# A change to a kernel

A Trainium2 kernel in Tile for eight cores. Each change is traced through the code before it is run; then its result is given, and at the end why.

## The inputs

From the reference program:

~~~python
D_MODEL = 2048
BATCH = 1
SEQ = 512
DEPTH = 1
HEAD_DIM = 64
FOX_HEADS = 8
SWA_HEADS = 8
SWA_KV_HEADS = 2
MOBA_HEADS = 8
FOX_WIDTH = FOX_HEADS * HEAD_DIM
SWA_WIDTH = SWA_HEADS * HEAD_DIM
SWA_KV_WIDTH = SWA_KV_HEADS * HEAD_DIM
MOBA_WIDTH = MOBA_HEADS * HEAD_DIM
Q_BLOCK = 128
SWA_WINDOW = 128
MOBA_BLOCK = 256
MOBA_TOPK = 3
MOBA_Q_CHUNK = 64
DEEPNORM_ALPHA = (2.0 * DEPTH) ** 0.25
DEEPNORM_BETA = (8.0 * DEPTH) ** -0.25
LN_EPS = 1e-5
FORGET_BIAS_INIT = 2.0
NEG_INF = -1e30
IN_SEGMENTS = (
    ("fox_q", FOX_WIDTH), ("fox_k", FOX_WIDTH), ("fox_v", FOX_WIDTH), ("fox_z", FOX_WIDTH), ("fox_f", FOX_HEADS),
    ("swa_q", SWA_WIDTH), ("swa_k", SWA_KV_WIDTH), ("swa_v", SWA_KV_WIDTH), ("swa_z", SWA_WIDTH),
    ("moba_q", MOBA_WIDTH), ("moba_k", MOBA_WIDTH), ("moba_v", MOBA_WIDTH), ("moba_z", MOBA_WIDTH),
    ("gate_fox", D_MODEL), ("gate_swa", D_MODEL), ("gate_moba", D_MODEL),
)
N_IN = sum(size for _, size in IN_SEGMENTS)
def setup_float32(seed: int = 0) -> dict:
    key = jax.random.key(0)
    ks = jax.random.split(key, 11)
    f32 = jnp.float32
    x = jax.random.normal(ks[0], (BATCH, SEQ, D_MODEL), f32)
    col_scale = jnp.concatenate([jnp.full((size,), DEEPNORM_BETA if name.endswith("_v") else 1.0, f32)
                                 for name, size in IN_SEGMENTS])
    forget_offset = jnp.concatenate([jnp.full((size,), FORGET_BIAS_INIT if name == "fox_f" else 0.0, f32)
                                     for name, size in IN_SEGMENTS])
    w_in = jax.random.normal(ks[1], (DEPTH, D_MODEL, N_IN), f32) * (D_MODEL ** -0.5) * col_scale
    b_in = 0.02 * jax.random.normal(ks[2], (DEPTH, N_IN), f32) + forget_offset
    swa_sinks = 0.5 * jax.random.normal(ks[3], (DEPTH, SWA_HEADS), f32)
    w_branch_fox = jax.random.normal(ks[4], (DEPTH, FOX_WIDTH, D_MODEL), f32) * (FOX_WIDTH ** -0.5) * DEEPNORM_BETA
    w_branch_swa = jax.random.normal(ks[5], (DEPTH, SWA_WIDTH, D_MODEL), f32) * (SWA_WIDTH ** -0.5) * DEEPNORM_BETA
    w_branch_moba = jax.random.normal(ks[6], (DEPTH, MOBA_WIDTH, D_MODEL), f32) * (MOBA_WIDTH ** -0.5) * DEEPNORM_BETA
    w_out = jax.random.normal(ks[7], (DEPTH, D_MODEL, D_MODEL), f32) * (D_MODEL ** -0.5) * DEEPNORM_BETA
    ln_gain = 1.0 + 0.02 * jax.random.normal(ks[8], (DEPTH, D_MODEL), f32)
    ln_bias = 0.02 * jax.random.normal(ks[9], (DEPTH, D_MODEL), f32)
    return {"x": x, "w_in": w_in, "b_in": b_in, "swa_sinks": swa_sinks,
            "w_branch_fox": w_branch_fox, "w_branch_swa": w_branch_swa, "w_branch_moba": w_branch_moba,
            "w_out": w_out, "ln_gain": ln_gain, "ln_bias": ln_bias}
def setup_float32(seed=0):
    import zlib
    import numpy as np
    out = dict(_drawn_inputs(seed))
    spreads = {}
    factors = {'b_in': 3.101,
     'swa_sinks': 8.0,
     'w_branch_swa': 3.345,
     'w_branch_moba': 2.983,
     'ln_gain': 8.207,
     'ln_bias': 7.974,
     'w_branch_fox': 5.018}
    for name, (base, spread) in spreads.items():
        noise = np.random.default_rng([zlib.crc32(name.encode()), seed]).standard_normal(out[name].shape)
        drawn = base * np.exp(spread * noise) if base else spread * noise
        out[name] = __import__('jax').numpy.asarray(drawn.astype(out[name].dtype))
    for name, factor in factors.items():
        out[name] = (out[name] * factor).astype(out[name].dtype)
    return out
def setup_inputs():
    return {k: jnp.asarray(v).astype(jnp.bfloat16) for k, v in setup_float32(0).items()}
~~~

## The kernel

This version passes the check below.

~~~python
import numpy as np
import concourse.bass as bass
from concourse import mybir
F32 = mybir.dt.float32
BF = mybir.dt.bfloat16
A = mybir.AluOpType
AF = mybir.ActivationFunctionType
D = 2048
S = 512
NK = 16
ALPHA = 2.0 ** 0.25
EPS = 1e-5
NEG = -1e30
GROUPS = [list(range(8))]
def input_shard_spec():
    return {}
def kernel(tc, ins, outs):
    nc = tc.nc
    x = ins["x"][0]
    w = ins["w_in"][0]
    b_in = ins["b_in"]
    out = outs[0][0]
    wkp = w.rearrange("(k p) n -> p k n", p=128)
    per_core = np.zeros((8, 8), np.float32)
    for c in range(8):
        per_core[c, 0] = 2.0 ** -(c + 1)
        per_core[c, 1] = NEG if c % 4 == 0 else 0.0
        per_core[c, 2:6] = [2.0 ** -(4 * (c // 4) + i + 1) for i in range(4)]
    per_core = nc.inline_tensor(per_core, name="per_core_tab")
    with tc.sbuf_pool(name="sb", bufs=1) as sb, tc.psum_pool(name="ps", bufs=1) as psp:
        BUFS = {"g": 2, "t": 3, "x": 2, "o": 1}
        def ps(tag, shape=(128, 512), dt=F32, name="bank"):
            return psp.tile(list(shape), dt, tag=tag, name=name, bufs=BUFS[tag])
        xs = [sb.tile([128, 4, 512], BF, name=f"xs{c}", tag=f"xs{c}") for c in range(4)]
        xT = sb.tile([128, NK, 128 + S], BF, name="xT")
        W = sb.tile([128, NK, 3, 2, 64], BF, name="W", tag="big16")
        Wvf = sb.tile([128, NK, 129], BF, name="Wvf")
        Wsq = [sb.tile([128, 4, 2, 256], BF, name=f"Wsq{c}", tag=f"wsq{c}") for c in range(4)]
        Wkv = sb.tile([128, NK, 128], BF, name="Wkv")
        Wg = sb.tile([128, NK, 3, 256], BF, name="Wg")
        Wb = sb.tile([128, 8, 256], BF, name="Wb")
        Wbs = sb.tile([128, 4, 256], BF, name="Wbs")
        Wo = sb.tile([128, 2, D], BF, name="Wo")
        xv = x.rearrange("(t p) d -> p t d", p=128)
        def load_x(c, h, eng):
            cs = slice((c * 2 + h) * 256, (c * 2 + h + 1) * 256)
            eng.dma_start(out=xs[c][:, :, h * 256:h * 256 + 256], in_=xv[:, :, cs])
        load_x(0, 0, nc.sync)
        load_x(0, 1, nc.scalar)
        pid = nc.partition_id()
        grp = pid // 4
        blk_n = pid % 4
        ident = sb.tile([128, 128], BF, name="ident")
        nc.gpsimd.memset(ident[:], 0.0)
        nc.gpsimd.affine_select(out=ident[:], in_=ident[:], compare_op=A.not_equal, fill=1.0, base=0,
                                pattern=[[-1, 128]], channel_multiplier=1)
        wfox = w[:, 0:2048].rearrange("(k p) (g h d) -> p k g h d", p=128, g=4, h=8)
        wmob = w[:, 3336:5384].rearrange("(k p) (g h d) -> p k g h d", p=128, g=4, h=8)
        me = bass.ds(pid, 1)
        wgv = w[:, 5384:11528].rearrange("(k p) (g n) -> p k g n", p=128, g=3)
        cs = bass.ds(pid * 256, 256)
        def load_gate(g, n=2):
            for c in range(n):
                ks = slice(c * (NK // n), (c + 1) * (NK // n))
                nc.sync.dma_start(out=Wg[:, ks, g], in_=wgv[:, ks, g, cs])
        for c in range(4):
            ks = slice(c * 4, c * 4 + 4)
            if c:
                load_x(c, 0, nc.sync)
                load_x(c, 1, nc.scalar)
            nc.sync.dma_start(out=Wg[:, ks, 0], in_=wgv[:, ks, 0, cs])
            for i, g in enumerate((0, 1, 3)):
                nc.sync.dma_start(out=W[:, ks, i, 0, :], in_=wfox[:, ks, g, me, :])
                nc.scalar.dma_start(out=W[:, ks, i, 1, :], in_=wmob[:, ks, g, me, :])
        for c in range(2):
            ks = slice(c * 8, c * 8 + 8)
            nc.sync.dma_start(out=Wvf[:, ks, 0:64], in_=wfox[:, ks, 2, me, :])
            nc.scalar.dma_start(out=Wvf[:, ks, 64:128], in_=wmob[:, ks, 2, me, :])
        nc.sync.dma_start(out=Wvf[:, :, 128:129], in_=wkp[:, :, bass.ds(pid + 2048, 1)])
        g8 = sb.tile([8, 2, 256], BF, name="g8")
        for i, n in enumerate(("ln_gain", "ln_bias")):
            nc.gpsimd.dma_start(out=g8[:, i, :], in_=ins[n][0].rearrange("(c f) -> c f", c=8))
        spread = sb.tile([8, 128], BF, name="spread")
        nc.gpsimd.memset(spread[:], 0.0)
        sp3 = spread[:].rearrange("p (r c) -> p r c", c=8)
        nc.gpsimd.affine_select(out=sp3, in_=sp3, compare_op=A.not_equal, fill=1.0, base=0,
                                pattern=[[0, 16], [-1, 8]], channel_multiplier=1)
        bT = sb.tile([128, 3], BF, name="bT")
        bv = sb.tile([128, 129], BF, name="bv")
        bsq = sb.tile([128, 2, 2], BF, name="bsq")
        bkv = sb.tile([128, 2], BF, name="bkv")
        bg = sb.tile([128, 3, 2], BF, name="bg")
        pc = sb.tile([128, 8], F32, name="pc")
        sk = sb.tile([128, 4], BF, name="sk")
        bcol = lambda off, n: b_in[0, bass.ds(off, n)].unsqueeze(1)
        brow = lambda off, n: b_in[0, bass.ds(off, n)].partition_broadcast(128)
        for i, (o0, o1) in enumerate([(0, 3336), (512, 3848), (1536, 4872)]):
            nc.gpsimd.dma_start(out=bT[0:64, i:i + 1], in_=bcol(pid * 64 + o0, 64))
            nc.gpsimd.dma_start(out=bT[64:128, i:i + 1], in_=bcol(pid * 64 + o1, 64))
        nc.gpsimd.dma_start(out=bv[:, 0:64], in_=brow(pid * 64 + 1024, 64))
        nc.gpsimd.dma_start(out=bv[:, 64:128], in_=brow(pid * 64 + 4360, 64))
        nc.gpsimd.dma_start(out=bv[:, 128:129], in_=brow(pid + 2048, 1))
        nc.gpsimd.dma_start(out=pc[:], in_=per_core[me, :].squeeze(0).partition_broadcast(128))
        for i, o in enumerate((2056, 2824)):
            nc.gpsimd.dma_start(out=bsq[:, i, :], in_=b_in[0, bass.ds(grp * 256 + o, 256)].rearrange("(m p) -> p m", p=128))
        nc.gpsimd.dma_start(out=bkv[0:64, 0:1], in_=bcol(grp * 64 + 2568, 64))
        nc.gpsimd.dma_start(out=bkv[64:128, 0:1], in_=bcol(grp * 64 + 2568, 64))
        nc.gpsimd.dma_start(out=bkv[64:128, 1:2], in_=bcol(grp * 64 + 2696, 64))
        nc.gpsimd.dma_start(out=sk[:], in_=ins["swa_sinks"][0, bass.ds(grp * 4, 4)].partition_broadcast(128))
        for g in range(3):
            nc.gpsimd.dma_start(out=bg[:, g, :], in_=b_in[0, bass.ds(pid * 256 + 5384 + g * 2048, 256)].rearrange("(m p) -> p m", p=128))
        for c in range(2):
            ks = slice(c * 8, c * 8 + 8)
            for c2 in (2 * c, 2 * c + 1):
                for i, o in enumerate((2056, 2824)):
                    nc.sync.dma_start(out=Wsq[c2][:, :, i, :], in_=wkp[:, c2 * 4:c2 * 4 + 4, bass.ds(grp * 256 + o, 256)])
            for i, o in enumerate((2568, 2696)):
                nc.sync.dma_start(out=Wkv[:, ks, i * 64:i * 64 + 64], in_=wkp[:, ks, bass.ds(grp * 64 + o, 64)])
        load_gate(2)
        load_gate(1)
        hd = "(h d) c -> d h c"
        nc.sync.dma_start(out=Wb[0:64], in_=ins["w_branch_fox"][0].rearrange(hd, d=64)[:, :, cs])
        nc.sync.dma_start(out=Wb[64:128], in_=ins["w_branch_moba"][0].rearrange(hd, d=64)[:, :, cs])
        nc.sync.dma_start(out=Wbs[:], in_=ins["w_branch_swa"][0].rearrange("(t p) c -> p t c", p=128)[:, :, cs])
        nc.sync.dma_start(out=Wo[:], in_=ins["w_out"][0, cs, :].rearrange("(m p) e -> p m e", p=128))
        xr = sb.tile([128, 4, 256], BF, name="xr")
        nc.sync.dma_start(out=xr[:], in_=x.flatten().rearrange("(b s p f) -> s p b f", b=4, s=8, p=128)[me].squeeze(0))
        gb = [sb.tile([128, 256], F32, name=f"gb{i}") for i in range(2)]
        qf = sb.tile([128, 512], BF, name="qf")
        qm = sb.tile([128, 512], BF, name="qm")
        Vf = sb.tile([128, 4, 128], BF, name="Vf")
        Vm = sb.tile([128, 4, 128], BF, name="Vm")
        sq = sb.tile([128, 4, 128], BF, name="sq")
        Vs = sb.tile([128, 2, 2, 128], BF, name="Vs")
        svT = sb.tile([128, 256], BF, name="svT")
        nc.gpsimd.memset(xT[:, :, 0:128], 0.0)
        nc.gpsimd.memset(qf[64:128], 0.0)
        nc.gpsimd.memset(qm[0:64], 0.0)
        nc.gpsimd.memset(Vf[:, :, 64:128], 0.0)
        nc.gpsimd.memset(Vm[:, :, 0:64], 0.0)
        nc.gpsimd.memset(sq[:], 0.0)
        nc.gpsimd.memset(Vs[:], 0.0)
        nc.gpsimd.memset(svT[0:64], 0.0)
        causneg = sb.tile([128, 128], BF, name="causneg")
        nc.gpsimd.memset(causneg[:], 0.0)
        nc.gpsimd.affine_select(out=causneg[:], in_=causneg[:], compare_op=A.is_ge, fill=NEG, base=0,
                                pattern=[[-1, 128]], channel_multiplier=1)
        tri = sb.tile([128, 512], BF, name="tri")
        nc.gpsimd.memset(tri[:], 8.0)
        nc.gpsimd.affine_select(out=tri[:], in_=tri[:], compare_op=A.is_ge, fill=0.0, base=0,
                                pattern=[[1, 512]], channel_multiplier=-1)
        mb = sb.tile([128, 512], F32, name="mb", tag="mb")
        nc.gpsimd.iota(mb[:], pattern=[[8, 512]], base=-8 * 384, channel_multiplier=-8, allow_small_or_imprecise_dtypes=True)
        sd = sb.tile([128, 256], F32, name="sd")
        nc.gpsimd.iota(sd[:], pattern=[[8, 256]], base=-8 * 128, channel_multiplier=-8, allow_small_or_imprecise_dtypes=True)
        smask = sb.tile([128, 256], F32, name="smask")
        nc.gpsimd.memset(smask[:], 0.0)
        nc.gpsimd.affine_select(out=smask[:], in_=smask[:], compare_op=A.is_ge, fill=NEG, base=128,
                                pattern=[[-1, 256]], channel_multiplier=1)
        nc.gpsimd.affine_select(out=smask[:], in_=smask[:], compare_op=A.is_gt, fill=NEG, base=0,
                                pattern=[[1, 256]], channel_multiplier=-1)
        nc.vector.tensor_scalar(out=mb[:], in0=mb[:], scalar1=pc[:, 0:1], scalar2=None, op0=A.mult)
        nc.gpsimd.affine_select(out=mb[:], in_=mb[:], compare_op=A.is_ge, fill=NEG, base=384,
                                pattern=[[-1, 512]], channel_multiplier=1)
        blk = sb.tile([128, 128], F32, name="blk")
        nc.gpsimd.memset(blk[:], -1.0 / D)
        blk3 = blk[:].rearrange("p (r c) -> p r c", c=8)
        nc.gpsimd.affine_select(out=blk3, in_=blk3, compare_op=A.is_ge, fill=0.0, base=0,
                                pattern=[[-8, 16], [0, 8]], channel_multiplier=1)
        nc.gpsimd.affine_select(out=blk3, in_=blk3, compare_op=A.is_ge, fill=0.0, base=7,
                                pattern=[[8, 16], [0, 8]], channel_multiplier=-1)
        one = sb.tile([128, 1], F32, name="one")
        nc.gpsimd.memset(one[:], 1.0)
        eps = sb.tile([128, 2], F32, name="eps")
        nc.gpsimd.memset(eps[:], EPS)
        ida = sb.tile([128, 2, 128], BF, name="ida")
        nc.gpsimd.tensor_scalar(out=ida[:, 0], in0=ident[:], scalar1=ALPHA, scalar2=None, op0=A.mult)
        nc.vector.scalar_tensor_tensor(out=ida[:, 1], in0=ident[:], scalar=ALPHA, in1=ida[:, 0], op0=A.mult, op1=A.subtract)
        bTf = sb.tile([128, 3], F32, name="bTf")
        bh = sb.tile([128, 9], F32, name="bh")
        tg = sb.tile([128, 3, 2, 512], F32, name="tg")
        T = [ps("t", name=f"T{i}") for i in range(3)]
        def flip(k):
            xp = ps("x", [128, 4, 128], BF, name="xp")
            for t in range(4):
                nc.tensor.transpose(xp[:, t, :], xs[k // 4][:, t, k % 4 * 128:k % 4 * 128 + 128], ident[:])
            nc.vector.tensor_copy(xT[:, k, 128:640], xp[:].rearrange("p t f -> p (t f)"))
        def gate(g, m, k0=0, k1=NK, gp=None):
            gp = ps("g", name="gp") if gp is None else gp
            for k in range(k0, k1):
                nc.tensor.matmul(gp[:], lhsT=Wg[:, k, g, m * 128:(m + 1) * 128], rhs=xT[:, k, 128:640], start=k == 0, stop=k == NK - 1)
            if k1 == NK:
                i = 3 + g * 2 + m
                return nc.scalar.activation(tg[:, g, m], gp[:], AF.Tanh, bias=bh[:, i:i + 1], scale=0.5)
        g0 = [ps("g", name=f"g0{m}") for m in range(2)]
        def gates(k):
            if k < NK:
                for m in range(2):
                    gate(0, m, k, k + 1, g0[m])
        flip(0)
        flip(1)
        gates(0)
        flip(2)
        gates(1)
        for k in range(NK):
            if k == 4:
                gbp = ps("o", [128, 2, 256], name="gbp")
                nc.tensor.matmul(gbp[:], lhsT=spread[:], rhs=g8[:], start=True, stop=True)
                for i in range(2):
                    nc.scalar.copy(gb[i][:], gbp[:, i])
            if k == 11:
                nc.vector.tensor_copy(bTf[:], bT[:])
                nc.vector.tensor_scalar(out=bh[:, 0:1], in0=bT[:, 2:3], scalar1=0.5, scalar2=None, op0=A.mult)
                nc.vector.tensor_scalar(out=bh[:, 1:3], in0=bsq[:, 1, :], scalar1=0.5, scalar2=None, op0=A.mult)
                nc.vector.tensor_scalar(out=bh[:, 3:9], in0=bg[:].rearrange("p a b -> p (a b)"), scalar1=0.5, scalar2=None, op0=A.mult)
            gates(k + 2)
            if k + 3 < NK:
                flip(k + 3)
            for i in range(3):
                nc.tensor.matmul(T[i][:], lhsT=W[:, k, i].rearrange("p a d -> p (a d)"), rhs=xT[:, k, 128:640], start=k == 0, stop=k == NK - 1)
        bsf = sb.tile([128, 6], F32, name="bsf")
        nc.vector.tensor_copy(bsf[:, 0:4], bsq[:].rearrange("p a b -> p (a b)"))
        nc.vector.tensor_copy(bsf[:, 4:5], bkv[:, 0:1])
        nc.vector.tensor_copy(bsf[64:128, 5:6], bkv[64:128, 1:2])
        skf = sb.tile([128, 2, 4], F32, name="skf")
        nc.vector.tensor_copy(skf[:, 0], sk[:])
        nc.vector.tensor_scalar(out=skf[:, 1], in0=sk[:], scalar1=8.0, scalar2=None, op0=A.mult)
        nc.vector.tensor_scalar(out=smask[:, 0:128], in0=smask[:, 0:128], scalar1=pc[:, 1:2], scalar2=None, op0=A.add)
        sbias = sb.tile([128, 4, 256], F32, name="sbias", tag="sbias")
        for i in range(4):
            nc.vector.scalar_tensor_tensor(out=sbias[:, i], in0=sd[:], scalar=pc[:, 2 + i:3 + i], in1=smask[:], op0=A.mult, op1=A.add)
        kT = sb.tile([128, 512], BF, name="kT")
        nc.vector.tensor_scalar(out=qm[64:128], in0=T[0][64:128], scalar1=bTf[64:128, 0:1], scalar2=None, op0=A.add)
        nc.scalar.activation(qf[0:64], T[0][0:64], AF.Identity, bias=bTf[0:64, 0:1])
        nc.vector.tensor_scalar(out=kT[:], in0=T[1][:], scalar1=bTf[:, 1:2], scalar2=None, op0=A.add)
        zt = sb.tile([128, 2, 512], F32, name="zt", tag="zt")
        nc.scalar.activation(zt[:, 0], T[2][:], AF.Tanh, bias=bh[:, 0:1], scale=0.5)
        nc.vector.tensor_scalar(out=zt[:, 1], in0=T[2][:], scalar1=bTf[:, 2:3], scalar2=None, op0=A.add)
        nc.vector.scalar_tensor_tensor(out=zt[:, 0], in0=zt[:, 0], scalar=1.0, in1=zt[:, 1], op0=A.add, op1=A.mult)
        fl = sb.tile([128, 6, 4], F32, name="fl")
        for t in range(4):
            vp = ps("g", [128, 129], name="vp")
            for k in range(NK):
                nc.tensor.matmul(vp[:], lhsT=xT[:, k, 128 + t * 128:256 + t * 128], rhs=Wvf[:, k], start=k == 0, stop=k == NK - 1)
            nc.vector.tensor_tensor(out=Vf[:, t, 0:64], in0=vp[:, 0:64], in1=bv[:, 0:64], op=A.add)
            nc.vector.tensor_tensor(out=Vm[:, t, 64:128], in0=vp[:, 64:128], in1=bv[:, 64:128], op=A.add)
            nc.vector.tensor_tensor(out=fl[:, 0, t:t + 1], in0=vp[:, 128:129], in1=bv[:, 128:129], op=A.add)
        mine = sb.tile([128, 768], BF, name="mine")
        every = sb.tile([128, 8, 768], BF, name="every")
        PTt = sb.tile([128, 2, 4, 512], BF, name="PTf", tag="ptf")
        PTf = {"f": PTt[:, 0], "m": PTt[:, 1]}
        PTs = sb.tile([128, 8, 128], BF, name="PTs")
        xsw = sb.tile([128, NK, 256], BF, name="xsw", tag="xsw")
        def softmax(at, sp, kn, bias, sink=None):
            L = at.tile([128, 512], F32, name="L")
            sm = at.tile([128, 4], F32, name="sm")
            nc.vector.tensor_tensor_reduce(out=L[:, 0:kn], in0=sp, in1=bias, scale=1.0, scalar=-3e38,
                                           op0=A.add, op1=A.max, accum_out=sm[:, 0:1])
            if sink is not None:
                nc.vector.tensor_scalar(out=sm[:, 1:2], in0=sm[:, 0:1], scalar1=sink[1], scalar2=-0.125, op0=A.max, op1=A.mult)
            else:
                nc.vector.tensor_scalar(out=sm[:, 1:2], in0=sm[:, 0:1], scalar1=-0.125, scalar2=None, op0=A.mult)
            P = at.tile([128, 512], BF, name="P")
            nc.scalar.activation(P[:, 0:kn], L[:, 0:kn], AF.Exp, bias=sm[:, 1:2], scale=0.125, accum_out=sm[:, 2:3])
            if sink is not None:
                nc.scalar.activation(sm[:, 3:4], sink[0], AF.Exp, bias=sm[:, 1:2])
                nc.vector.tensor_tensor(out=sm[:, 2:3], in0=sm[:, 2:3], in1=sm[:, 3:4], op=A.add)
            nc.vector.reciprocal(sm[:, 3:4], sm[:, 2:3])
            Pn = at.tile([128, 512], BF, name="Pn")
            nc.vector.tensor_scalar(out=Pn[:, 0:kn], in0=P[:, 0:kn], scalar1=sm[:, 3:4], scalar2=None, op0=A.mult)
            return Pn
        def logits(n, t):
            kn = (t + 1) * 128
            qs = slice(t * 128, kn)
            sp = ps("t", name="sp")
            if n == "f":
                nc.tensor.matmul(sp[:, 0:kn], lhsT=qf[:, qs], rhs=kT[:, 0:kn], start=True, stop=False)
                nc.tensor.matmul(sp[:, kn - 128:kn], lhsT=ident[:], rhs=causneg[:], start=False, stop=True)
            else:
                nc.tensor.matmul(sp[:, 0:kn], lhsT=qm[:, qs], rhs=kT[:, 0:kn], start=True, stop=True)
            return sp
        def attend(at, n, t, sp):
            kn = (t + 1) * 128
            bias = negc[:, 0:kn] if n == "f" else mb[:, 512 - kn:512]
            Pn = softmax(at, sp[:, 0:kn], kn, bias)
            pp = ps("x", [128, 4, 128], BF, name="pp")
            for j in range(t + 1):
                nc.tensor.transpose(pp[:, j], Pn[:, j * 128:kn if j == t else (j + 1) * 128], ident[:])
            nc.vector.tensor_copy(PTf[n][:, 0:t + 1, t * 128:kn], pp[:, 0:t + 1])
        early = [logits("m", t) for t in range(3)]
        negc = sb.tile([128, 512], F32, name="negc", tag="negc")
        with tc.sbuf_pool(name="att", bufs=3) as at:
            for c in range(4):
                nc.gpsimd.tensor_copy(xsw[:, c * 4:c * 4 + 4], xT[:, c * 4:c * 4 + 4, bass.ds(blk_n * 128, 256)])
            sqz = ps("g", [128, 4, 128], name="sqz")
            for i in range(4):
                for k in range(NK):
                    nc.tensor.matmul(sqz[:, i], lhsT=Wsq[k // 4][:, k % 4, i // 2, (i % 2) * 128:(i % 2) * 128 + 128], rhs=xsw[:, k, 128:256], start=k == 0, stop=k == NK - 1)
            skv = ps("g", [128, 256], name="skv")
            for k in range(NK):
                nc.tensor.matmul(skv[:], lhsT=Wkv[:, k], rhs=xsw[:, k], start=k == 0, stop=k == NK - 1)
            zsw = sb.tile([128, 2, 2, 128], F32, name="zsw")
            for j in range(2):
                nc.vector.tensor_scalar(out=sq[0:64, 2 * j], in0=sqz[0:64, j], scalar1=bsf[0:64, j:j + 1], scalar2=None, op0=A.add)
                nc.scalar.activation(sq[64:128, 2 * j + 1], sqz[64:128, j], AF.Identity, bias=bsf[64:128, j:j + 1])
                nc.scalar.activation(zsw[:, 0, j], sqz[:, 2 + j], AF.Tanh, bias=bh[:, 1 + j:2 + j], scale=0.5)
                nc.vector.tensor_scalar(out=zsw[:, 1, j], in0=sqz[:, 2 + j], scalar1=bsf[:, 2 + j:3 + j], scalar2=None, op0=A.add)
            nc.vector.scalar_tensor_tensor(out=zsw[:, 0], in0=zsw[:, 0], scalar=1.0, in1=zsw[:, 1], op0=A.add, op1=A.mult)
            skT = sb.tile([128, 256], BF, name="skT")
            for h in range(2):
                nc.vector.tensor_scalar(out=skT[h * 64:h * 64 + 64], in0=skv[0:64], scalar1=bsf[h * 64:h * 64 + 64, 4:5], scalar2=None, op0=A.add)
            nc.scalar.activation(svT[64:128], skv[64:128], AF.Identity, bias=bsf[64:128, 5:6])
            vsp = ps("x", [128, 2, 128], BF, name="vsp")
            for j in range(2):
                nc.tensor.transpose(vsp[:, j], svT[:, j * 128:(j + 1) * 128], ident[:])
            for a in range(2):
                nc.vector.tensor_copy(Vs[:, a, :, a * 64:a * 64 + 64], vsp[:, :, 64:128])
            nc.scalar.activation(fl[:, 1], fl[:, 0], AF.Abs)
            nc.scalar.activation(fl[:, 1], fl[:, 1], AF.Exp, scale=-1.0)
            nc.scalar.activation(fl[:, 1], fl[:, 1], AF.Ln, bias=1.0)
            nc.vector.scalar_tensor_tensor(out=fl[:, 2], in0=fl[:, 0], scalar=0.0, in1=fl[:, 1], op0=A.min, op1=A.subtract)
            fh = sb.tile([128, 2, 4], BF, name="fh")
            nc.vector.tensor_scalar(out=fh[:, 0], in0=fl[:, 2], scalar1=-1.0, scalar2=None, op0=A.mult)
            nc.vector.scalar_tensor_tensor(out=fh[:, 1], in0=fl[:, 2], scalar=-1.0, in1=fh[:, 0], op0=A.mult, op1=A.subtract)
            fb = sb.tile([128, 2, 4, 128], BF, name="fb")
            for i in range(2):
                nc.vector.tensor_copy(fb[:, i], fh[:, i].unsqueeze(2).to_broadcast([128, 4, 128]))
            ncp = ps("o", name="ncp")
            for t in range(4):
                for i in range(2):
                    nc.tensor.matmul(ncp[:, t * 128:512], lhsT=fb[:, i, t], rhs=tri[:, 0:512 - t * 128], start=t == 0 and i == 0, stop=t == 3 and i == 1)
            nc.scalar.copy(negc[:], ncp[:])
            for t in range(4):
                attend(at, "m", t, early[t] if t < 3 else logits("m", t))
            for t in range(4):
                attend(at, "f", t, logits("f", t))
            ofm = ps("o", name="ofm")
            for t in range(4):
                qs = slice(t * 128, (t + 1) * 128)
                for n, Vn in (("m", Vm), ("f", Vf)):
                    for j in range(t + 1):
                        nc.tensor.matmul(ofm[:, qs], lhsT=Vn[:, j], rhs=PTf[n][:, j, qs], start=n == "m" and j == 0, stop=n == "f" and j == t)
            nc.vector.tensor_tensor(out=mine[:, 0:512], in0=ofm[:], in1=zt[:, 0], op=A.mult)
            ppn = []
            for i in range(4):
                sp = ps("t", [128, 256], name="ssp")
                nc.tensor.matmul(sp[:], lhsT=sq[:, i], rhs=skT[:], start=True, stop=True)
                ppn.append(softmax(at, sp[:], 256, sbias[:, i], (skf[:, 0, i:i + 1], skf[:, 1, i:i + 1])))
                pp = ps("x", [128, 2, 128], BF, name="spp")
                for j in range(2):
                    nc.tensor.transpose(pp[:, j], ppn[i][:, j * 128:(j + 1) * 128], ident[:])
                nc.vector.tensor_copy(PTs[:, 2 * i:2 * i + 2], pp[:])
            osw = ps("o", [128, 2, 128], name="osw")
            for i in range(4):
                a = i % 2
                for j in range(2):
                    nc.tensor.matmul(osw[:, i // 2], lhsT=Vs[:, a, j], rhs=PTs[:, 2 * i + j], start=a == 0 and j == 0, stop=a == 1 and j == 1)
            nc.vector.tensor_tensor(out=mine[:, 512:768].rearrange("p (a b) -> p a b", a=2), in0=osw[:], in1=zsw[:, 0], op=A.mult)
        recv = [sb.tile([128, 8, 256], BF, name=f"recv{b}", tag=f"wsq{b}") for b in range(4)]
        ov = out.flatten().rearrange("(b s p f) -> b p s f", b=4, s=8, p=128)
        final = [sb.tile([128, 8, 256], BF, name=f"final{b}", tag=f"xs{b}") for b in range(4)]
        gate(2, 0)
        gate(2, 1)
        def after(late, early):
            tc.add_manual_dep(late.ins, early.ins.name, mybir.DependencyInfo(mybir.DependencyClass.NoSync, mybir.DependencyReason.DATA), reason="order")
        with tc.collective(replica_groups=GROUPS, shared_outs=[t[:] for t in [every] + recv + final], sems=10) as cc:
            inc = cc.remote_dma_broadcast_einops(every[:], mine[:], remote_sem=cc.sems[0], repeat="R p f -> S p R f")
            cc.wait_inc(cc.sems[0], inc, acquire=[every[:]])
            gate(1, 0)
            last_tanh = gate(1, 1)
            after(nc.scalar.activation(eps[:, 1:2], eps[:, 0:1], AF.Sqrt), last_tanh)
            yT = sb.tile([128, 2, 512], BF, name="yT")
            u = [sb.tile([128, 3, 512], F32, name=f"u{m}", tag=("ptf", "xsw")[m]) for m in range(2)]
            stt = lambda o, t_, p_: nc.vector.scalar_tensor_tensor(out=o, in0=t_, scalar=1.0, in1=p_, op0=A.add, op1=A.mult)
            B = []
            for m in range(2):
                ms = slice(m * 128, (m + 1) * 128)
                bf, bm = ps("t" if m == 0 else "x", name="bf"), ps("t" if m == 0 else "x", name="bm")
                bs = ps("t" if m == 0 else "o", [128, 4, 128], name="bs")
                B.append((bf, bm))
                for h in range(4):
                    gq, j = h // 2, h % 2
                    nc.tensor.matmul(bs[:], lhsT=Wbs[:, h, ms], rhs=every[:, gq * 4:gq * 4 + 4, 512 + j * 128:640 + j * 128], start=h == 0, stop=h == 3)
                for h in range(8):
                    st = dict(start=h == 0, stop=h == 7)
                    nc.tensor.matmul(bf[:], lhsT=Wb[0:64, h, ms], rhs=every[0:64, h, 0:512], **st)
                    nc.tensor.matmul(bm[:], lhsT=Wb[64:128, h, ms], rhs=every[64:128, h, 0:512], **st)
                stt(u[m][:, 2], tg[:, 1, m], bs[:].rearrange("p a b -> p (a b)"))
            def combine(m, q):
                stt(u[m][:, 0, q], tg[:, 0, m, q], B[m][0][:, q])
                stt(u[m][:, 1, q], tg[:, 2, m, q], B[m][1][:, q])
                nc.vector.tensor_tensor(out=u[m][:, 0, q], in0=u[m][:, 0, q], in1=u[m][:, 2, q], op=A.add)
                nc.vector.tensor_tensor(out=yT[:, m, q], in0=u[m][:, 0, q], in1=u[m][:, 1, q], op=A.add)
            combine(0, slice(0, 512))
            rows = [slice(b * 128, (b + 1) * 128) for b in range(4)]
            combine(1, rows[0])
            combine(1, rows[1])
            partt = sb.tile([128, 4, D], BF, name="part", tag="big16")
            last = {}
            def chain(engine, ins):
                if engine in last:
                    after(ins, last[engine])
                last[engine] = ins
            def project(b):
                part = partt[:, b]
                ops = [ps("gtgt"[e], name="op") for e in range(4)]
                for m, e in ([(m, e) for m in range(2) for e in range(4)] if b == 0 else [(m, e) for e in range(4) for m in range(2)]):
                        op = ops[e]
                        mm = nc.tensor.matmul(op[:], lhsT=yT[:, m, b * 128:(b + 1) * 128], rhs=Wo[:, m, e * 512:(e + 1) * 512], start=m == 0, stop=m == 1)
                        if b >= 2:
                            chain("pe", mm)
                for e, op in enumerate(ops):
                    if b == 3 and e == 3:
                        c = e * 512
                        nc.scalar.activation(part[:, c:c + 256], op[:, 0:256], AF.Copy, scale=0.25)
                        nc.vector.tensor_scalar(out=part[:, c + 256:c + 512], in0=op[:, 256:512], scalar1=0.25, scalar2=None, op0=A.mult)
                        continue
                    dst = part[:, e * 512:(e + 1) * 512]
                    if e % 2 or (b < 2 and e == 0):
                        nc.scalar.activation(dst, op[:], AF.Copy, scale=0.25)
                    else:
                        nc.vector.tensor_scalar(out=dst, in0=op[:], scalar1=0.25, scalar2=None, op0=A.mult)
                inc = cc.remote_dma_broadcast_einops(
                    recv[b][:].rearrange_multi_partition("(p c) r f -> p c r f", c=8), part.rearrange("p (c f) -> p c f", c=8),
                    remote_sem=cc.sems[1 + b], rearrange="R (S p) c f -> S p c R f", strict_dest=False)
                cc.wait_inc(cc.sems[1 + b], inc, acquire=[recv[b][:]])
            parts_of = [[slice(0, 128)]] * 3 + [[slice(0, 64), slice(64, 128)]]
            hps, hss, mvs = [], [], []
            def reduce_rows(b):
                hp = ps("xxtx"[b], name="hp")
                hs = sb.tile([128, 2, 256], F32, name=f"hs{b}", tag=("zt", "sbias", "negc", "mb")[b])
                mv = sb.tile([128, 8], F32, name=f"mv{b}")
                for i in range(2):
                    chain("pe", nc.tensor.matmul(hp[:, 0:256], lhsT=ida[:, i], rhs=xr[:, b], start=i == 0, stop=False))
                for r in range(8):
                    chain("pe", nc.tensor.matmul(hp[:, 0:256], lhsT=ident[:], rhs=recv[b][:, r], start=False, stop=r == 7))
                hps.append(hp[:, 0:256])
                hss.append(hs)
                mvs.append((mv, hp[:, 256:257], hp[:, 257:258], hp[:, 256:258]))
            def row_sums(b):
                mv, h = mvs[b][0], hps[b]
                chain("act", nc.scalar.activation(hss[b][:, 1], h, AF.Identity, accum_out=mv[:, 0:1]))
                chain("act", nc.scalar.activation(hss[b][:, 0], h, AF.Square, accum_out=mv[:, 1:2]))
            def row_means(b):
                chain("pe", nc.tensor.matmul(mvs[b][3], lhsT=blk[:], rhs=mvs[b][0][:, 0:2], start=True, stop=True))
            def variance(b):
                mv, nmean, nsq, _ = mvs[b]
                chain("dve", nc.vector.tensor_scalar(out=mv[:, 4:5], in0=nmean, scalar1=nmean, scalar2=nsq, op0=A.mult, op1=A.add))
                chain("dve", nc.vector.tensor_scalar(out=mv[:, 5:6], in0=mv[:, 4:5], scalar1=0.0, scalar2=None, op0=A.min))
                chain("act", nc.scalar.activation(mv[:, 7:8], mv[:, 5:6], AF.Sqrt, bias=eps[:, 0:1], scale=-1.0))
            def centre(b):
                chain("dve", nc.vector.scalar_tensor_tensor(out=hss[b][:, 1], in0=hss[b][:, 1], scalar=mvs[b][1], in1=gb[0][:], op0=A.add, op1=A.mult))
            def rstd(b):
                chain("dve", nc.vector.reciprocal(mvs[b][0][:, 6:7], mvs[b][0][:, 7:8]))
            def scale(b):
                for ps_ in parts_of[b]:
                    chain("dve", nc.vector.scalar_tensor_tensor(out=final[b][ps_, 0], in0=hss[b][ps_, 1], scalar=mvs[b][0][ps_, 6:7], in1=gb[1][ps_], op0=A.mult, op1=A.add))
            project(0)
            combine(1, rows[2])
            project(1)
            combine(1, rows[3])
            project(2)
            reduce_rows(0)
            row_sums(0)
            project(3)
            for step, b in [(row_means, 0), (variance, 0), (reduce_rows, 1), (centre, 0), (rstd, 0), (scale, 0), (row_sums, 1),
                            (reduce_rows, 2), (row_means, 1), (row_sums, 2), (variance, 1), (reduce_rows, 3), (centre, 1), (rstd, 1),
                            (scale, 1), (row_means, 2), (row_sums, 3), (variance, 2), (centre, 2), (rstd, 2), (scale, 2),
                            (row_means, 3), (variance, 3), (centre, 3), (rstd, 3), (scale, 3)]:
                step(b)
            pieces = [(b, ps_) for b in range(4) for ps_ in parts_of[b]]
            for arm in tc.SwitchCoreId([mybir.EngineType.Pool], n=512):
                for n, (b, ps_) in enumerate(pieces if arm.logical % 8 else []):
                    cc.remote_dma_broadcast_einops(final[b][ps_], final[b][ps_, 0], remote_sem=cc.sems[5 + n], repeat="R p f -> S p R f")
            for n, (b, ps_) in enumerate(pieces):
                cc.wait_inc(cc.sems[5 + n], 7 * 2, acquire=[final[b][ps_]])
            with tc.If(pid == 0):
                for b, ps_ in pieces:
                    nc.sync.dma_start(out=ov[b][ps_], in_=final[b][ps_])
~~~

## The check

Each version is built for the chip and then run in the instruction-level simulator with its race detector on. The run must end, and the outputs must be finite and agree with the reference within bounds. A version can fail by a data race, a semaphore race, a deadlock, NaN or inf, wrong values, a read of memory that it has not written, or a refusal by the build. The simulator fills memory that was never written with NaN and refuses most reads of bytes that still belong to an earlier tile. Tile gives a tile its slot at its first write; tiles of one tag take their slots in the order in which the code first writes them, while other ready work may be reordered; a deadlock over slots is found when the kernel is built.

## Change 1, to the kernel above

~~~diff
--- before.py
+++ after.py
@@ -413,7 +413,7 @@
                     if b == 3 and e == 3:
                         c = e * 512
                         nc.scalar.activation(part[:, c:c + 256], op[:, 0:256], AF.Copy, scale=0.25)
-                        nc.vector.tensor_scalar(out=part[:, c + 256:c + 512], in0=op[:, 256:512], scalar1=0.25, scalar2=None, op0=A.mult)
+                        last["dve"] = nc.vector.tensor_scalar(out=part[:, c + 256:c + 512], in0=op[:, 256:512], scalar1=0.25, scalar2=None, op0=A.mult)
                         continue
                     dst = part[:, e * 512:(e + 1) * 512]
                     if e % 2 or (b < 2 and e == 0):
@@ -465,15 +465,17 @@
             project(3)
             for step, b in [(row_means, 0), (variance, 0), (reduce_rows, 1), (centre, 0), (rstd, 0), (scale, 0), (row_sums, 1),
                             (reduce_rows, 2), (row_means, 1), (row_sums, 2), (variance, 1), (reduce_rows, 3), (centre, 1), (rstd, 1),
-                            (scale, 1), (row_means, 2), (row_sums, 3), (variance, 2), (centre, 2), (rstd, 2), (scale, 2),
-                            (row_means, 3), (variance, 3), (centre, 3), (rstd, 3), (scale, 3)]:
+                            (scale, 1), (row_means, 2), (row_sums, 3), (variance, 2), (centre, 2), (rstd, 2),
+                            (row_means, 3), (variance, 3), (scale, 2), (centre, 3), (rstd, 3), (scale, 3)]:
                 step(b)
             pieces = [(b, ps_) for b in range(4) for ps_ in parts_of[b]]
+            cc.remote_dma_broadcast_einops(final[0][:], final[0][:, 0], remote_sem=cc.sems[5], repeat="R p f -> S p R f")
             for arm in tc.SwitchCoreId([mybir.EngineType.Pool], n=512):
                 for n, (b, ps_) in enumerate(pieces if arm.logical % 8 else []):
-                    cc.remote_dma_broadcast_einops(final[b][ps_], final[b][ps_, 0], remote_sem=cc.sems[5 + n], repeat="R p f -> S p R f")
+                    if n:
+                        cc.remote_dma_broadcast_einops(final[b][ps_], final[b][ps_, 0], remote_sem=cc.sems[5 + n], repeat="R p f -> S p R f")
             for n, (b, ps_) in enumerate(pieces):
-                cc.wait_inc(cc.sems[5 + n], 7 * 2, acquire=[final[b][ps_]])
+                cc.wait_inc(cc.sems[5 + n], 7 * 2 if n else 16, acquire=[final[b][ps_]])
             with tc.If(pid == 0):
                 for b, ps_ in pieces:
                     nc.sync.dma_start(out=ov[b][ps_], in_=final[b][ps_])
~~~

### Trace

1. The diff, hunk by hunk.
 - `project(3)`, `e == 3`: the DVE half-evacuation is stored in `last["dve"]`; operands are unchanged.
 - Step list: `(scale, 2)` moves behind `(row_means, 3), (variance, 3)`.
 - A send of `final[0][:, 0]` into `final[0][:]` on `cc.sems[5]` now stands outside `tc.SwitchCoreId`.
 - Inside the switch, `if n:` drops piece 0.
 - The wait on `sems[5]` becomes 16; the others stay at 14.

2. `last["dve"]`. The first later `chain("dve", ...)` is in `variance(0)`, so it gains a NoSync edge from the `project(3)` evacuation. Can that close a cycle? The evacuation needs the `project(3)` matmuls, chained on PE behind `reduce_rows(0)`; these need `recv[0]`, `xr` and `yT`. `yT` comes from `combine`, which needs nothing from `variance`. `variance(0)` already needs `row_means(0)`, whose matmul is chained behind the `project(3)` matmuls. The new edge points the same way, so there is no cycle.

3. The reordered steps. The DVE order becomes rstd 2, the two variance ops of 3, scale 2, centre 3, rstd 3, scale 3 (two parts). `variance(3)` reads `hp3[:, 256:258]`, written by `row_means(3)`, which needs `mv3[:, 0:2]` from `row_sums(3)`, earlier in the list. `scale(2)` reads `hss[2][:, 1]`, `mv2[:, 6:7]` and `gb[1]`, all produced earlier. Does `hp3` still get a slot? Tag "x" has two; `hp0`, `hp1` and `hp3` use it, and `hp0` has its last reader in `centre(0)`, before `reduce_rows(3)`. That part closes.

4. Semaphore count. Before, cores 1 to 7 sent, and the wait was `7 * 2` = 14, so each sender adds 2 at a receiver. Now eight cores send piece 0: 8 * 2 = 16, which equals the new wait. Pieces 1 to 4 remain with seven senders, total 14, on `sems[6]` to `sems[9]`. With `sems=10`, indices 0 to 9 exist. No hang from counting.

5. Which slot does each sender write? The pattern is `repeat="R p f -> S p R f"`. The first send uses the same pattern, `mine` into `every[:]` with shape `[128, 8, 768]`; no other line writes a core's own slot of `every`, yet its branch matmuls read all eight. So the broadcast includes the sender, and R is the sender's rank. Core 3's 128 x 256 block goes to `final[0][:, 3]` on every core; core 7's goes to `final[0][:, 7]`.

6. First trip of the new case: core 0. Its block goes to `final[0][:, 0]` on all cores. On core 3 the local `scale(0)` writes `out=final[b][ps_, 0]`, and core 3's own send reads `final[0][:, 0]`. In the old code only `arm.logical % 8` nonzero sent, so nobody remotely wrote slot 0; remote writes to slots 1 to 7 and the local use of slot 0 were disjoint. Now core 0's write and core 3's staging block name the same bytes.

7. Does something order them? Core 0's send follows its own `scale(0)`, which needs `recv[0]`, so core 3 has sent its `project(0)` part. That says nothing about core 3's `scale(0)`, which comes after its own `project(3)`, `row_means(0)` and `variance(0)`. A ready signal for a shared output could cover only the earlier use of the `xs0` bytes; no printed line makes core 0 wait for core 3's later DVE write or for the end of its DMA read. Core 3's `wait_inc(sems[5], 16)` comes after its send was issued and protects only the final readers.

8. Could DMA order rescue it? The Trainium skill's DMA page says two DMAs are not ordered by sharing an engine or queue, and that the completion semaphore is the available ordering. Here the DMAs are on different cores with no such wait. If core 0's data lands between core 3's `scale(0)` and its read, core 3 sends core 0's rows as its own; if it lands earlier, the DVE write overlaps it.

9. Core 0 itself: its send has source `final[0][:, 0]` and self-destination `final[0][:, 0]`, the same bytes with the same values. That is a second overlap, harmless in value. Only core 0 stores to `ov`, so slot damage elsewhere matters only through what the other cores send.

10. Weighing. Chains, slots and counts hold. The fault is core 0's remote write into slot 0 of seven peers, unordered against their DVE write and DMA read of those bytes. The conflict exists on every schedule; wrong values depend on timing. The forecast is a data race reported on `final[0]`.

Verdict before the run: it fails with a data race (chance of passing: 9 in 100).

### Result

The version failed with a data race.

~~~text
concourse.bass_interp.WorkerRaceCondition: Worker process crashed during simulation: 2 (exit code 1), 3 (exit code 1), 4 (exit code 1), 5 (exit code 1), 6 (exit code 1), 7 (exit code 1), 8 (exit code 1)
Worker 2 raised bass_rust.RaceCondition: Multi-core race on final0_940: prior op issued by core 1, current op issued by core 0 (detected on core 1)
WRITE(final0_940) without proper synchronization with prior op READ(final0_940) that updates DMAHOSTGEN2_88 to 32, but this WRITE only waited on DMAHOSTGEN2_88 >= 0. The prior op reads the source of core 1's remote-DMA group 6: 6 of 8 directions arrived; core 1 semaphore 106: arrival value 2, this WRITE is ordered after 0; core 2 semaphore 106: arrival value 8, this WRITE is ordered after 0; core 3 semaphore 106: arrival value 8, this WRITE is ordered after 0; core 7 semaphore 106: arrival value 8, this WRITE is ordered after 0; core 4 semaphore 106: arrival value 8, this WRITE is ordered afte [cut]
Prior Instruction I-1256 :  PL RemoteDMABroadcastHostgenTriggerAnt wait:S[DVE_88]>=162 out=[dt.bfloat16@final0_940_set:[[2048, 128], [1, 2048]]] in=[dt.bfloat16@final0_940_set:[[2048, 128], [1, 256]]] contiguous_bytes=512 remote_sem=106 remote_sem_name=collective_5_88 local_sem_update=SyncUpdate(sync_type='semaphore', id=133, ant_name='DMAHOSTGEN2_88', update_mode='sem-add-imm', update_value=16, update_reg=None) src_stride_d=0 src_stride_i=262144 src_stride_j=0 dst_stride_s=512 dst_stride_i=262144 dst_stride_j=0 dim_i=128 dim_j=1 dst_shared=False cce=0 cce_dtype=0 replica_group_size=8 port_pee [cut]
[cut]
~~~

## Trying a fix

Steps 6 and 7 found this: core 0's write of final0_940 on core 1 meets core 1's source READ, unordered (DMAHOSTGEN2_88 reaches 32, waited >= 0). Piece 0 needs a source outside `final[0]`; `kT` is dead by then. Pieces 1 to 4 exclude core 0, hence stay.

~~~diff
--- before.py
+++ after.py
@@ -455,5 +455,6 @@
             def scale(b):
                 for ps_ in parts_of[b]:
-                    chain("dve", nc.vector.scalar_tensor_tensor(out=final[b][ps_, 0], in0=hss[b][ps_, 1], scalar=mvs[b][0][ps_, 6:7], in1=gb[1][ps_], op0=A.mult, op1=A.add))
+                    dst = final[b][ps_, 0] if b else kT[ps_, 0:256]
+                    chain("dve", nc.vector.scalar_tensor_tensor(out=dst, in0=hss[b][ps_, 1], scalar=mvs[b][0][ps_, 6:7], in1=gb[1][ps_], op0=A.mult, op1=A.add))
             project(0)
             combine(1, rows[2])
@@ -470,5 +471,5 @@
                 step(b)
             pieces = [(b, ps_) for b in range(4) for ps_ in parts_of[b]]
-            cc.remote_dma_broadcast_einops(final[0][:], final[0][:, 0], remote_sem=cc.sems[5], repeat="R p f -> S p R f")
+            cc.remote_dma_broadcast_einops(final[0][:], kT[:, 0:256], remote_sem=cc.sems[5], repeat="R p f -> S p R f")
             for arm in tc.SwitchCoreId([mybir.EngineType.Pool], n=512):
                 for n, (b, ps_) in enumerate(pieces if arm.logical % 8 else []):
~~~

`scale(0)` and the send's read now use local bytes that no peer writes, and `final[0]` is filled only by the eight pushes into separate slots, as `every` is. The count stays 16 and no space is added. `kT` was last read by the logits matmuls, long before. The main risk is a second fault hidden by this one: the first write of `final[0]` is now the broadcast, so the handshake over the `xs0` bytes must cover it, as it does for `recv`. Chance of passing: 85 in 100.

The patched version passed the check.

The pass confirms that a private source removes the race and that a count of 16 fits eight senders. All eight cores still send piece 0 outside the switch, so the change keeps its aim. The patch cures the fault and adds no order between cores. It gives up nothing of the change. The reordered steps and `last["dve"]` were not tested alone, and the patched version was not run on a chip.

## Why change 1 failed

The rule is the message's: a remote write needs ordering after the peer's read of the same bytes. The Trainium skill's page on DMA agrees that a completion semaphore is the ordering available between DMAs. In the passing kernel no such order was needed, because `arm.logical % 8` kept core 0 from sending. On a chip this can do harm: core 1 could send core 0's rows, and core 0 would store them as core 1's slice.

The trace in hindsight. The forecast was right, and steps 6, 7 and 10 decided it. The worked pair was core 3; the message names core 1, with the same arithmetic. It also settles step 7's doubt about a ready signal, since the write is ordered after 0. Step 7 counts the DVE write of `scale(0)` too; the printed message names only the DMA read, so that half is likely, not shown. Step 9's overlap on core 0 was not among the printed workers, 2 to 8. In the patched version it is gone as well, because the source is `kT`.

To carry over. When a broadcast gains a sender, work out which slot that rank writes on every peer, and check whether the peer still reads or writes that slot, for instance as its own send source, with nothing that orders the two.
